# A change to a kernel

A Trainium2 kernel in raw Bass. Each change is traced through the code before it is run; then its result is given, and at the end why.

## The inputs

From the reference program:

~~~python
D_MODEL = 2048
BATCH = 1
SEQ = 256
DEPTH = 1
CHUNK = 64
EPS = 1e-6
S5_GROUPS = 32
S5_GROUP_DIM = 16
S5_WIDTH = S5_GROUPS * S5_GROUP_DIM
S5_STATE = 64
S5_DT_MIN = 1e-3
S5_DT_MAX = 1e-1
HG_HEADS = 6
HG_DK = 128
HG_DV = 128
HG_KEY_WIDTH = HG_HEADS * HG_DK
HG_WIDTH = HG_HEADS * HG_DV
ML_HEADS = 4
ML_DH = 192
ML_WIDTH = ML_HEADS * ML_DH
ML_CONV = 4
MIX_WIDTH = S5_WIDTH + HG_WIDTH + ML_WIDTH
N_BRANCH = 3
FFN_DIM = 5632
FFN_CONV = 3
IN_WIDTHS = (S5_WIDTH,
             HG_KEY_WIDTH, HG_KEY_WIDTH,
             HG_WIDTH, HG_WIDTH,
             ML_WIDTH, ML_WIDTH, ML_WIDTH,
             ML_HEADS, ML_HEADS,
             N_BRANCH * D_MODEL)
IN_TOTAL = 12040
_first_inputs = first_inputs
_narrow_inputs = first_inputs
Q_BLOCK = 128
D_PLE = 256
POOL_WIDTH = D_MODEL // 2
POOL_WINDOWS = (2, 4, 8, 16)
POOL_GROUPS = len(POOL_WINDOWS)
POOL_GROUP_WIDTH = POOL_WIDTH // POOL_GROUPS
V_HEAD = 128
MLA_HEADS = (D_MODEL // 2) // V_HEAD
QK_NOPE = 128
def setup_inputs(seed=0):
    out = dict(first_inputs(seed))
    for name, value in second_inputs(seed + 1).items():
        if name != "x":
            out[name + "_2"] = value
    return out
def setup_inputs(seed=0):
    import zlib
    import numpy as np
    out = dict(_drawn_inputs(seed))
    spreads = {}
    factors = {'mix_norm_gain_2': 8.0,
     'pool_scale_2': 7.062,
     'q_lat_gain_2': 8.0,
     'kv_lat_gain_2': 8.0,
     'w_uq_2': 4.839,
     'w_ukv_2': 3.541,
     'q_norm_gain_2': 8.0,
     'k_norm_gain_2': 8.0,
     'ffn_norm_gain_2': 8.0,
     'expert_u_2': 2.759,
     'ple_norm_gain_2': 64.0,
     'p_2': 3.546,
     'w_ple_gate_2': 5.296,
     'w_ple_proj_2': 3.546}
    for name, (base, spread) in spreads.items():
        noise = np.random.default_rng([zlib.crc32(name.encode()), seed]).standard_normal(out[name].shape)
        drawn = base * np.exp(spread * noise) if base else spread * noise
        out[name] = __import__('jax').numpy.asarray(drawn.astype(out[name].dtype))
    for name, factor in factors.items():
        out[name] = (out[name] * factor).astype(out[name].dtype)
    return out
~~~

## The kernel

This version passes the check below. Parts that the changes do not touch are left out, as marked.

~~~python
from contextlib import ExitStack
import numpy as np
import concourse.bass as bass
from concourse import mybir
F32 = mybir.dt.float32
F32R = mybir.dt.float32r
I32 = mybir.dt.int32
U32 = mybir.dt.uint32
ALU = mybir.AluOpType
ACT = mybir.ActivationFunctionType
AX = mybir.AxisListType
P = 128
T = 256
D = 2048
KD = D // P
EPS = 1e-6
SLOTS = 2
# ... lines 18 to 26 left out
NK = 128
NEG = -1e30
TWO_PI = 2 * np.pi
PI_A = 6.28125
PI_B = float(np.float32(np.round((TWO_PI - PI_A) * 2 ** 21) / 2 ** 21))
PI_C = float(np.float32(TWO_PI - PI_A - PI_B))
ROUND = 1.5 * 2 ** 23
# ... lines 34 to 39 stand in the diff
                  ("v", 6), ("o", 6), ("if", 1), ("ga", GATES_1), ("qk", 2), ("gb", 16), ("merge", 32),
                  ("wout", 16), ("up", 2 * FT), ("down", FT), ("in2", 17), ("pool", 1), ("uq", 2),
                  ("uqr", 1), ("ukn", 2), ("ukv", 2), ("wout2", 16), ("pq", 16), ("subk", 1),
                  ("eu", NK), ("ev", NK), ("pp", 2), ("pg", 16)):
    PANELS[_name] = _n
# ... lines 45 to 58 left out
SPLIT = ("gb", "merge", "wout", "up", "down", "in2", "wout2", "pq", "eu", "ev", "pg")
RUNS = _runs()
def split_index(n):
    return sum(min(n, end) - first for first, end, split in RUNS if split and first < n)
# ... lines 63 to 93 left out
OUT = {}
_n = 0
for _name, _k in (("z", 79), ("gc", 16), ("wout", 16), ("up", 2 * FT), ("in2", 17), ("wout2", 16),
                  ("pq", 16), ("eu", NK), ("pg", 16)):
    OUT[_name] = _n
# ... lines 99 to 106 left out
class Count:
    def __init__(self, eng, sem):
        self.eng, self.sem, self.base, self.i, self.per, self.k = eng, sem, 0, None, 0, 0
    def value(self):
        return self.base + self.k if self.i is None else self.i * self.per + (self.base + self.k)
    def mark(self, ins):
        ins.then_inc(self.sem, 1)
        self.k += 1
    def link(self, ins):
        self.mark(ins)
        self.eng.wait_ge(self.sem, self.value())
    def enter(self, i, per):
        self.base, self.k, self.i, self.per = self.base + self.k, 0, i, per
    def leave(self, times):
        assert self.k == self.per, (self.k, self.per)
        self.base, self.k, self.i = self.base + times * self.per, 0, None
def two_blocks_kernel(nc, xT, stream, params, consts, mixc, pT, pos, outT):
    ctx = ExitStack()
    with ctx:
        def sem(name):
            return ctx.enter_context(nc.semaphore(name))
        def sb(name, shape, dt=F32):
            return ctx.enter_context(nc.sbuf_tensor(name, shape, dt))
        ring = sb("ring", [P, SLOTS, D])
        par = sb("par", [P, NCOL])
        con = sb("con", [P, NCONST])
        rstd = sb("rstd", [P, T])
        cols = sb("cols", [P, 64])
        whi, wlo = (sb(name, [P, D], F32R) for name in ("whi", "wlo"))
# ... lines 136 to 142 stand in the diff
            with nc.sbuf_tensor("below_" + name, [P, at], F32), nc.sbuf_tensor(name, [P, n], dt) as a:
                pass
            return a
        Y0 = 79 * T + NMIX
        W1 = Y0 + KD * T
# ... lines 148 to 152 left out
        arena2 = sb("arena2", [P, ARENA2])
        res = sb("res", [P, KD * T])
        thi = [xhi[:, k * T:(k + 1) * T] for k in range(2)]
        tlo = [xlo[:, (14 + k) * T:(15 + k) * T] for k in range(2)]
        ps = ctx.enter_context(nc.psum_tensor("ps", [P, 8, BANK], F32))
        gates = nc.dram_tensor("gates", (NK * P * T, 1), F32, kind="Internal").ap()
# ... lines 159 to 228 left out
        A = area3(0, NK * T)
        q2 = area3(0, 16 * T)
        SCR = NK // 2 * T
        s12 = area3(SCR, 2 * 16 * NK)
# ... lines 233 to 243 left out
        TAIL = NK * T
# ... lines 245 to 253 left out
        landed = [sem(f"landed{s}") for s in range(4 * SLOTS)]
        w_hi = sem("w_hi")
        w_lo_pool, w_lo_dve = sem("w_lo_pool"), sem("w_lo_dve")
        quarter_used = sem("quarter_used")
# ... lines 258 to 264 left out
        panel_done = sem("panel_done")
        evac_done = sem("evac_done")
# ... lines 267 to 269 left out
        S = {k: sem(k) for k in (
            "s5_ldt", "s5_dt", "s5_mi", "s5_ma", "s5_bcopied", "s5_angle", "s5_sin", "s5_bu", "s5_state", "s5_y",
            "s5_pre", "s5_gelu", "s5_glu", "s5_sig", "ya_done",
            "hg_lbx", "hg_lbe", "hg_sig", "hg_silu", "hg_f", "hg_ln", "hg_exp", "hg_decay", "hg_eq", "hg_ek",
            "hg_sc", "hg_masked", "hg_vt", "hg_vtc", "hg_o", "hg_oc", "hg_sq", "hg_ss", "hg_ms", "hg_rt",
            "yb_done", "ml_conv", "ml_ca", "ml_qk", "ml_qkc", "ml_ax", "ml_e", "ml_e1", "ml_ln", "ml_rows",
            "ml_at", "ml_atc", "ml_vt", "ml_vtc", "ml_bc", "ml_x", "ml_w", "ml_sc", "ml_p", "ml_nd", "ml_h",
            "ml_sq", "ml_ss", "ml_ms", "ml_rt", "ml_og", "yc_done", "sig_ab", "branch_read", "merged_done",
# ... lines 278 to 284 stand in the diff
        def turn(i, per, v):
            return v if i is None else i * per + v
        def wait_landed(eng, n, q, i=None, per=0):
            eng.wait_ge(landed[4 * (n % SLOTS) + q], turn(i, 16 * per // SLOTS, 16 * (n // SLOTS + 1)))
        def high_parts(act, n, i=None, per=0):
            s, before = split_index(n), split_before(n)
            for g in range(4):
                wait_landed(act, n, g, i, per)
                if before is not None and g < 3:
                    act.wait_ge(quarter_used, turn(i, 3 * per, 3 * (s - 1) + g + 1))
                elif before is not None:
                    act.wait_ge(panel_done, turn(i, per, before + 1))
                act.activation(quarters(whi, g), quarters(ring[:, n % SLOTS, :], g), ACT.Copy).then_inc(w_hi, 1)
        def rests(eng, n, i=None, per=0):
            first, done = (0, w_lo_pool) if eng is nc.gpsimd else (1, w_lo_dve)
            for g in (first, first + 2):
                eng.wait_ge(w_hi, turn(i, 4 * per, 4 * split_index(n) + g + 1))
                eng.tensor_tensor(quarters(wlo, g), quarters(ring[:, n % SLOTS, :], g), quarters(whi, g).bitcast(F32),
                                  ALU.subtract).then_inc(done, 1)
        def rests_all(eng, n, i=None, per=0):
            for g in range(4):
# ... lines 306 to 311 stand in the diff
                with eng.Fori(0, turns) as i:
                    for j in range(4):
                        rests(eng, n + j, i, 4)
            for j in range(4 * turns, count):
                rests(eng, n + j)
        def parts_of(name):
            return (mhi, mlo) if name == "merged" else (xhi, xlo)
        def x_high(act, name, q, src, i=None):
            c = slice(4 * q * T, 4 * (q + 1) * T) if i is None else bass.ds(i * (4 * T), 4 * T)
            act.activation(parts_of(name)[0][:, c], src[:, c], ACT.Copy).then_inc(x_hi, 1)
        def x_rest(eng, name, src, q):
            c = slice(4 * q * T, 4 * (q + 1) * T)
            hi, lo = parts_of(name)
            eng.wait_ge(x_hi, XQ[name] + q + 1)
            eng.tensor_tensor(lo[:, c], src[:, c], hi[:, c].bitcast(F32), ALU.subtract) \
# ... lines 327 to 329 left out
        def _(sp):
            def fill(n, quarter=None, i=None):
                src = stream[n] if i is None else stream[bass.ds(i * 2 + n, 1)].rearrange("a p n -> p (a n)")
                for q in range(4) if quarter is None else (quarter,):
                    sp.dma_start(quarters(ring[:, n % SLOTS, :], q), quarters(src, q)).then_inc(landed[4 * (n % SLOTS) + q], 16)
            def refill(n, split, i=None):
                if not split:
                    sp.wait_ge(panel_done, turn(i, 2, n - 1))
                    fill(n, None, i)
                    return
                for q in range(4):
                    sp.wait_ge((w_lo_pool, w_lo_dve)[q % 2], turn(i, 4, 2 * split_index(n - 2) + q // 2 + 1))
# ... lines 342 to 345 left out
            for n in range(SLOTS):
                fill(n)
            sp.dma_start(mixcon[:], mixc).then_inc(mix_in, 16)
            for first, end, split in RUNS:
                first, end = first + SLOTS, min(end + SLOTS, NPANELS)
                turns = (end - first) // 2 if end - first >= 4 else 0
                if turns:
                    with sp.Fori(0, turns) as i:
# ... lines 354 to 363 left out
        def _(pe):
# ... lines 365 to 367 left out
            def slot(n, k, m=P, rows=slice(0, P)):
                return ring[rows, n % SLOTS, k * P:k * P + m]
            def project(n, p, src, i=None, pern=0, perp=0, norm=None):
                arrive(n, i, pern)
                if i is not None:
                    pe.wait_ge(evac_done, i * perp + (p - 3))
                elif p >= 4:
                    pe.wait_ge(evac_done, p - 3)
# ... lines 376 to 380 left out
                mm.then_inc(panel_done, 1)
            def quarter_ready(n, g, i=None, per=0):
                pe.wait_ge((w_lo_pool, w_lo_dve)[g % 2], turn(i, 2 * per, 2 * split_index(n) + g // 2 + 1))
            def products(out, k, hi, lo, start, stop, **kw):
                b = slice(k * P, (k + 1) * P)
                pe.matmul(out, whi[:, b], hi, start=start, stop=False, **kw)
                pe.matmul(out, whi[:, b], lo, start=False, stop=False, **kw)
                return pe.matmul(out, wlo[:, b], hi, start=False, stop=stop, **kw)
            def project_split(n, p, name, i=None, pern=4, perp=4, x=(xhi, xlo)):
                if i is not None or p >= 4:
                    pe.wait_ge(evac_done, turn(i, perp, p - 3))
                for g in range(4):
                    quarter_ready(n, g, i, pern)
                    if name:
                        pe.wait_ge((x_lo_pool, x_lo_dve)[g % 2], XQ[name] // 2 + g // 2 + 1)
# ... lines 396 to 401 stand in the diff
                    project_split(n, p, name)
                done = 1 if name else 0
                turns = (count - done) // 4
                with pe.Fori(0, turns) as i:
                    for j in range(done, done + 4):
                        project_split(n + j, p + j, None, i)
                for j in range(done + 4 * turns, count):
                    project_split(n + j, p + j, None)
            def project_loop(n, p, count, src, first=None):
# ... lines 411 to 414 left out
                if turns > 1:
                    with pe.Fori(0, turns) as i:
# ... lines 417 to 421 left out
            def square_quarter(r, sq, tiles, q, bank=4, i=None):
                pe.wait_ge(rms_sq, turn(i, 1, 4 * r + q + 1))
                n = tiles // 4
                for k in range(n * q, n * q + n):
                    x = sq[:, k * T:(k + 1) * T] if i is None else sq[:, bass.ds(i * (n * T) + k * T, T)]
# ... lines 427 to 432 left out
            def split_residual(n, p, name, r):
# ... lines 434 to 437 left out
                with pe.Fori(0, 2) as i:
# ... lines 439 to 444 left out
            def accumulate_all(n, count, tiles_before):
                def one(k, i=None, first=False, end=False):
                    pe.wait_ge(tile_lo, turn(i, 4, tiles_before + k + 1))
                    for g in range(4):
                        quarter_ready(n + k, g, i, 4)
                        w = slice(g * BANK, (g + 1) * BANK)
                        for b in range(2):
                            hi, lo = (a[k % 2][:, b * P:(b + 1) * P] for a in (thi, tlo))
                            pe.matmul(ps[:, 4 * b + g, :], hi, whi[:, w], start=first, stop=False)
                            pe.matmul(ps[:, 4 * b + g, :], hi, wlo[:, w], start=False, stop=False)
                            mm = pe.matmul(ps[:, 4 * b + g, :], lo, whi[:, w], start=False, stop=end)
                        mm.then_inc(quarter_used if g < 3 else panel_done, 1)
                one(0, first=True)
                turns = (count - 2) // 4
                with pe.Fori(0, turns) as i:
# ... lines 460 to 477 left out
            pe.wait_ge(panel_done, PANELS["s5"])
            pe.sem_inc(panel_done, 1)
            def s5_inputs(g):
                pe.wait_ge(evac_done, g + 1)
                if g:
                    pe.wait_ge(S["s5_pre"], g)
                for j in range(4):
                    rows = slice(32 * j, 32 * j + 32)
                    for c in range(2):
                        mm = pe.matmul(ps[:, 4 + j, c * T:(c + 1) * T], s5b[rows, c * 512 + g * P:c * 512 + (g + 1) * P],
                                       zt(ZU + g)[rows, :], start=True, stop=True, skip_group_check=True)
# ... lines 489 to 505 left out
            for m in range(4):
                for k in range(4):
                    mm = pe.matmul(ps[:, 4 + m, 0:T], slot(n, 4 * m + k), yt(k), start=(k == 0), stop=(k == 3))
                mm.then_inc(S["s5_glu"] if m < 3 else panel_done, 1)
            def hg_values(h):
                if h == 0:
                    pe.wait_ge(evac_done, ZG)
# ... lines 513 to 537 left out
            def hg_output(h):
# ... lines 539 to 541 left out
                pe.matmul(ps[:, 5, P:T], hvt[:, 0:P], hms[:, T:T + P], start=False, stop=True,
                          skip_group_check=True).then_inc(S["hg_o"], 1)
# ... lines 544 to 553 left out
            for h in range(HG):
                mm = pe.matmul(ps[:, 4 + h // 2, (h % 2) * T:(h % 2 + 1) * T], ones, zt(ZF + h), start=True, stop=True,
                               skip_group_check=True)
# ... lines 557 to 574 left out
            pe.sem_inc(panel_done, 2)
# ... lines 576 to 589 left out
            def ml_scores(h):
# ... lines 591 to 595 left out
                pe.matmul(ps[:, 4, T:2 * T], sel, mrow[:, 5 * T:6 * T], start=True, stop=True,
                          skip_group_check=True).then_inc(S["ml_bc"], 1)
                for b in range(2):
                    for ki, (kt, k0, kr, _) in enumerate(head_parts(h)):
                        mm = pe.matmul(ps[:, 5, b * T:b * T + T - b * P],
                                       mca[k0:k0 + kr, kt * T + b * P:kt * T + (b + 1) * P],
                                       zt(ZC + kt)[k0:k0 + kr, b * P:T], start=(ki == 0), stop=(ki == 1),
                                       skip_group_check=True)
# ... lines 604 to 624 left out
            for h in range(MH):
                for ki, (kt, k0, kr, _) in enumerate(head_parts(h)):
                    mm = pe.matmul(ps[:, 4 + h, 0:T], ones[k0:k0 + kr, :],
                                   mca[k0:k0 + kr, kt * T:(kt + 1) * T], start=(ki == 0), stop=(ki == 1),
                                   skip_group_check=True)
            mm.then_inc(S["ml_ss"], 1)
            gates(GATES_HEAD * MH + 3, 16 - GATES_HEAD * MH - 3)
            def merge(m, i=None):
# ... lines 633 to 638 left out
                for g in range(4):
                    quarter_ready(n + 1, g, i, 8)
                    for k in range(4 * g, 4 * g + 4):
                        part = 0 if k < 4 else 1 if k < 10 else 2
                        mm = products(ps[:, 4 + 2 * (m % 2) + part // 2, (part % 2) * T:(part % 2 + 1) * T], k, yhi(k), ylo(k),
                                      k in (0, 4, 10), k in (3, 9, 15), skip_group_check=True)
                    mm.then_inc(quarter_used if g < 3 else panel_done, 1)
# ... lines 646 to 653 left out
            pe.wait_ge(evac_done, OUT["in2"])
# ... lines 655 to 662 left out
            for c in range(8):
# ... lines 664 to 668 left out
                mm.then_inc(S["po_y"] if c < 7 else panel_done, 1)
# ... lines 670 to 674 left out
            def small(n, blocks, src, m=P, width=P, last=False):
# ... lines 676 to 684 left out
                if last:
                    pe.wait_ge(S["at_q"], o)
                    pe.sem_inc(panel_done, 1)
# ... lines 688 to 693 left out
            def head_sums(r):
                pe.wait_ge(S["at_sq"], r + 1)
                for h in range(AH):
                    out = ps[:, 4 * r + h // 2, (h % 2) * T:(h % 2 + 1) * T]
                    c = h * T if r == 0 else 0
                    pe.matmul(out, ones, sq[:, h * T:(h + 1) * T], start=True, stop=False, skip_group_check=True)
                    mm = pe.matmul(out, ones[0:64, :], vsq[0:64, c:c + T], start=False, stop=True, skip_group_check=True)
# ... lines 701 to 710 left out
            pe.wait_ge(evac_done, OUT["wout2"])
# ... lines 712 to 716 left out
            for c in range(2):
                n = PANELS["ukv"] + c
                arrive(n)
                for b in range(2):
                    pe.wait_ge(S["at_qc"], o - 3)
                    for k in range(4):
                        at = (12 + k) * T + b * P
                        mm = pe.matmul(ps[:, 4 + o % 4, :], z2[:, at:at + P], ring[:, n % SLOTS, k * BANK:(k + 1) * BANK],
# ... lines 725 to 728 left out
                pe.sem_inc(panel_done, 1)
# ... lines 730 to 734 left out
            def at_scores(h):
# ... lines 736 to 740 left out
                for b in range(2):
                    out = bank[:, b * P:b * P + P + b * P]
                    pe.matmul(out, q[:, b * P:(b + 1) * P], k[:, 0:P + b * P], start=True, stop=False, skip_group_check=True)
                    mm = pe.matmul(out, qq[0:64, b * P:(b + 1) * P], kk[0:64, 0:P + b * P], start=False, stop=True,
                                   skip_group_check=True)
                mm.then_inc(S["at_s"], 1)
            def at_values(h):
# ... lines 748 to 757 left out
                pe.matmul(ps[:, 7, 0:T], vtm[:, h * P:(h + 1) * P], pt[u][:, 0:T], start=True, stop=False, skip_group_check=True)
                pe.matmul(ps[:, 7, P:T], vtm[:, 1024 + h * P:1024 + (h + 1) * P], pt[u][:, T:3 * P], start=False, stop=True,
                          skip_group_check=True).then_inc(S["at_o"], 1)
# ... lines 761 to 765 left out
            split_residual(PANELS["wout2"], OUT["wout2"], "y", 6)
            split_loop(PANELS["pq"], OUT["pq"], KD, "ffn2")
            n = PANELS["subk"]
            arrive(n)
            for b in range(2):
                if b:
                    pe.wait_ge(S["pk_sc"], 4)
                for c in range(16):
                    if c % 4 == 0 and b == 0:
                        pe.wait_ge(evac_done, OUT["eu"])
                    mm = pe.matmul(ps[:, 4 + c // 4, (c % 4) * P:(c % 4 + 1) * P], q2[:, c * T + b * P:c * T + (b + 1) * P],
                                   slot(n, c), start=True, stop=True, skip_group_check=True)
# ... lines 778 to 784 stand in the diff
            pe.wait_ge(S["res_done"], 16)
            pe.wait_ge(p_in, 16)
            for half in range(2):
                n = PANELS["pp"] + half
                arrive(n)
# ... lines 790 to 792 left out
                for m in range(8 * half, 8 * half + 8):
                    for k in range(2):
                        mm = pe.matmul(ps[:, m // 2, (m % 2) * T:(m % 2 + 1) * T], slot(n, m % 8 * 2 + k), pTs[:, k * T:(k + 1) * T],
                                       start=(k == 0), stop=(k == 1), skip_group_check=True)
                mm.then_inc(panel_done, 1)
            pe.wait_ge(S["pp_ev"], 4)
            split_loop(PANELS["pg"], OUT["pg"], KD, "ple")
        @block.vector
        def _(dve):
            step = Count(dve, dve_step)
            evac = Count(dve, evac_done)
            L = step.link
            N = {}
            def tell(name, ins):
                if name not in N:
                    N[name] = Count(dve, S[name])
                N[name].link(ins)
# ... lines 810 to 815 left out
            rms_c = {k: Count(dve, s) for k, s in (("ms", rms_ms), ("out", rms_out))}
            def normalise(r, src, dst, gain, tiles, bank=4):
                dve.wait_ge(rms_ss, r + 1)
                rms_c["ms"].link(ts(rstd[:], ps[:, bank, 0:T], 1.0 / (tiles * P), EPS, ALU.mult, ALU.add))
                dve.wait_ge(rms_rt, r + 1)
                L(dve.reciprocal(rstd[:], rstd[:]))
                for k in range(tiles):
                    c = slice(k * T, (k + 1) * T)
                    last = stt(dst[:, c], src[:, c], pc(gain, k), rstd[:], ALU.mult, ALU.mult)
                    if (k + 1) % (tiles // 4) == 0:
                        rms_c["out"].link(last)
                    else:
                        step.mark(last)
            def reduce_angle(ang, turns):
                L(ts(turns, ang, 1 / TWO_PI, ROUND, ALU.mult, ALU.add))
                L(ts(turns, turns, ROUND, None, ALU.subtract))
                for part in (PI_A, PI_B, PI_C):
                    L(stt(ang, turns, -part, ang, ALU.mult, ALU.add))
                return ts(ang, ang, 3.1415925, -3.1415925, ALU.min, ALU.max)
            def add_residual(p, count):
                for j in range(4):
                    evac_add(p + j, j)
                with dve.Fori(0, count // 4 - 1) as i:
                    evac.enter(i, 4)
                    for j in range(4, 8):
                        evac_add(p + j, j, i)
                    evac.leave(count // 4 - 1)
            def evac_add(p, j, i=None):
                n = panel_of(p)
                rests(dve, n + 1, i, 4)
                dve.wait_ge(panel_done, turn(i, 4, n + 1))
                c = res[:, j * T:(j + 1) * T] if i is None else res[:, bass.ds(i * (4 * T) + j * T, T)]
                evac.link(tt(c, c, ps[:, p % 4, 0:T], ALU.add))
            def panel_of(p):
                return p - OUT["wout"] + PANELS["wout"] if p < OUT["up"] else p - OUT["wout2"] + PANELS["wout2"]
# ... lines 851 to 869 left out
            for out, a, b, op in ((s[9], s[7], s[6], ALU.add), (s[10], s[6], s[7], ALU.subtract)):
# ... lines 871 to 877 left out
            L(dve.tensor_copy(s5b, ring[:, n % SLOTS, 0:1024]))
# ... lines 879 to 983 left out
            for k in range(6):
                x, w = zt(ZC + k), mca[:, k * T:(k + 1) * T]
                dve.wait_ge(evac_done, ZC + k + 1)
# ... lines 987 to 993 left out
            dve.wait_ge(evac_done, ZIF + 1)
# ... lines 995 to 1038 left out
            for c, (k, n) in enumerate(Y_PARTS):
                dve.wait_ge(y_hi, c + 1)
                dve.tensor_tensor(ylo(k, n), yt(k, n), yhi(k, n).bitcast(F32), ALU.subtract).then_inc(y_lo, 1)
            dve.wait_ge(S["sig_ab"], 1)
            N["branch_read"], N["merged_done"] = Count(dve, S["branch_read"]), Count(dve, S["merged_done"])
            def merge(m, i=None):
# ... lines 1045 to 1048 left out
                dve.wait_ge(panel_done, v(PANELS["merge"] + 2 * m + 2, 8))
                L(tt(mg[0], a, gate(ZGA), ALU.mult))
                L(tt(mg[1], b, gate(ZGB), ALU.mult))
                dve.wait_ge(evac_done, v(OUT["gc"] + m + 1, 4))
# ... lines 1053 to 1055 left out
            dve.wait_ge(w_lo_dve, 2 * split_index(PANELS["merge"] + 2))
# ... lines 1057 to 1076 left out
            dve.wait_ge(evac_done, OUT["wout"])
# ... lines 1078 to 1084 left out
            def ffn_pair(u, i):
                for half, f in ((0, fa), (1, fb)):
# ... lines 1087 to 1090 left out
                    dve.wait_ge(panel_done, i * 4 + (PANELS["up"] + 2 * u + half + 1))
# ... lines 1092 to 1103 left out
            def add_all(n, src, r, rows):
                dve.wait_ge(panel_done, n)
# ... lines 1106 to 1112 left out
            def tile_rest(k, src, before, i=None, per=4):
                dve.wait_ge(tile_hi, turn(i, per, before + k + 1))
# ... lines 1115 to 1136 left out
            dve.wait_ge(evac_done, OUT["in2"] + 8)
            src = z2
            for k in range(4):
# ... lines 1140 to 1148 left out
                rests(dve, PANELS["in2"] + 10 + 2 * k)
                last = tt(pb[2][:, c], pb[2][:, c], z2[:, c], ALU.subtract)
# ... lines 1151 to 1155 left out
            for c in range(8):
                if c < 7:
                    dve.wait_ge(S["po_y"], c + 1)
                else:
                    dve.wait_ge(panel_done, PANELS["pool"] + 1)
# ... lines 1161 to 1203 left out
            rests(dve, PANELS["wout2"])
            x_rest(dve, "y", y2, 1)
            scale = 192 ** -0.5
            for h in range(AH):
# ... lines 1208 to 1212 left out
                L(dve.tensor_reduce(k[:, 0:1], sc[u][:, 0:P], AX.X, ALU.max))
                L(dve.tensor_reduce(k[:, 1:2], sc[u][:, P:384], AX.X, ALU.max))
# ... lines 1215 to 1225 left out
            dve.wait_ge(evac_done, OUT["wout2"])
            evac.base, evac.k = OUT["wout2"], 0
            add_residual(OUT["wout2"], KD)
# ... lines 1229 to 1231 left out
            rests_loop(dve, PANELS["pq"] + 1, 16 - 1)
            rests(dve, PANELS["eu"])
# ... lines 1234 to 1237 left out
                L(dve.max(vals[:, 8:16], src))
                L(dve.max_index(idx[:, 8:16], vals[:, 8:16], src))
            eu = PANELS["eu"] + 1
            for b in range(2):
# ... lines 1242 to 1248 stand in the diff
                    top16(val[:, 16 * k:16 * k + 16], vidx[:, 16 * k:16 * k + 16], s12[:, k * NK:(k + 1) * NK])
                v4 = val[:, 256 * b:256 * b + 256].rearrange("p (h s k) -> p h s k", s=2, k=16)
                cb4 = cand[:, 2048 * b:2048 * b + 2048].rearrange("p (h i j) -> p h i j", i=16, j=16)
                L(tt(cb4, v4[:, :, 0, :].unsqueeze(3).to_broadcast([P, PH, 16, 16]),
                     v4[:, :, 1, :].unsqueeze(2).to_broadcast([P, PH, 16, 16]), ALU.add))
# ... lines 1254 to 1260 stand in the diff
            top = cval.rearrange("p (h k) -> p h k", k=16)[:, :, 0:1]
            L(dve.tensor_copy(gsum.unsqueeze(2), top))
            tell("pk_g", tt(c3, c3, gsum.unsqueeze(2).to_broadcast([P, 16, 16]), ALU.subtract))
            L(ts(cdu[0], cidx, 4, None, ALU.logical_shift_right))
            L(ts(cdu[1], cidx, 15, None, ALU.bitwise_and))
            L(dve.tensor_copy(cdf[0], cdu[0]))
            L(dve.tensor_copy(cdf[1], cdu[1]))
            L(dve.tensor_copy(vidf, vidx))
            e3 = eqt.rearrange("p (a j) -> p a j", j=16)
# ... lines 1270 to 1276 stand in the diff
                    i4 = vidf[:, 256 * b:256 * b + 256].rearrange("p (h s k) -> p h s k", s=2, k=16)[:, :, half, :]
                    L(tt(e4, e4, i4.unsqueeze(2).to_broadcast([P, PH, 16, 16]), ALU.mult))
                    L(dve.tensor_reduce(etm[:, half * T + b * P:half * T + (b + 1) * P], e3, AX.X, ALU.add))
            dve.wait_ge(res_parked, 16)
            at = cdf[0]
            L(stt(at, etm[:, 0:T], float(NK), etm[:, T:2 * T], ALU.mult, ALU.add))
            L(ts(at, at, float(T), con[:, CC["lane"]:CC["lane"] + 1], ALU.mult, ALU.add))
            L(ts(at[:, P:T], at[:, P:T], float(P), None, ALU.add))
            L(dve.tensor_copy(place, at))
            dve.wait_ge(S["pk_e"], 1)
# ... lines 1287 to 1298 stand in the diff
                    dve.wait_ge(gates_in[k // 4 % 2], turn(i, 16, 16 * (k // 8 + 1)))
                c = A[:, k * T:(k + 1) * T] if i is None else A[:, bass.ds(i * (8 * T) + k * T, T)]
                tell("gated", tt(c, c, gate_ring[k // 4 % 2][:, k % 4 * T:(k % 4 + 1) * T], ALU.mult))
            for k in range(2):
                gate(k)
            tile_rest(0, A, FT)
            with dve.Fori(0, NK // 8 - 1) as i:
                tile_c.enter(i, 8)
                N["gated"].enter(i, 8)
                for k in range(1, 9):
                    gate(k + 1, i)
                    tile_rest(k, A, FT, i, 8)
                    rests(dve, PANELS["ev"] + k, i, 8)
                tile_c.leave(NK // 8 - 1)
                N["gated"].leave(NK // 8 - 1)
            for k in range(NK - 7, NK):
                if k + 1 < NK:
                    gate(k + 1)
                tile_rest(k, A, FT)
                rests(dve, PANELS["ev"] + k)
            dve.wait_ge(res_back, 16)
            add_all(PANELS["ev"] + NK, res2, 1, rows2)
            def projected(half):
                dve.wait_ge(panel_done, PANELS["pp"] + half + 1)
# ... lines 1323 to 1327 left out
            rests(dve, PANELS["pg"])
            dve.wait_ge(panel_done, PANELS["pg"])
            x_rest(dve, "ple", nx(), 3)
            projected(1)
            N["out_ready"] = Count(dve, S["out_ready"])
            def finish(j, i=None):
                if j < KD - 1:
                    rests(dve, PANELS["pg"] + j + 1, i, 4)
                dve.wait_ge(evac_done, turn(i, 4, OUT["pg"] + j + 1))
                c, r = (a[:, j * T:(j + 1) * T] if i is None else a[:, bass.ds(i * (4 * T) + j * T, T)] for a in (ppj, res))
                L(tt(c, c, gt[:, j % 4 * T:(j % 4 + 1) * T], ALU.mult))
                tell("out_ready", tt(r, r, c, ALU.add))
            with dve.Fori(0, KD // 4 - 1) as i:
                step.enter(i, 4)
                N["out_ready"].enter(i, 4)
                for j in range(4):
                    finish(j, i)
                step.leave(KD // 4 - 1)
                N["out_ready"].leave(KD // 4 - 1)
# ... lines 1347 to 1349 left out
        def _(act):
            step = Count(act, act_step)
            evac = Count(act, evac_done)
            sq_c, rt_c = Count(act, rms_sq), Count(act, rms_rt)
            N = {}
            def tell(name, ins):
                if name not in N:
                    N[name] = Count(act, S[name])
                N[name].link(ins)
            def fn(out, x, f, **kw):
                return act.activation(out, x, f, **kw)
            def squares(src, dst, tiles, ready=None):
                for q in range(4):
                    if ready:
                        ready(q)
                    c = slice(q * tiles // 4 * T, (q + 1) * tiles // 4 * T)
                    sq_c.link(fn(dst[:, c], src[:, c], ACT.Square))
            def root(r):
                act.wait_ge(rms_ms, r + 1)
                rt_c.link(fn(rstd[:], rstd[:], ACT.Sqrt))
            def high_and_squares(n, p):
                with act.Fori(0, 4) as i:
                    sq_c.enter(i, 1)
                    for j in range(4):
                        high_parts(act, n + j, i, 4)
                    act.wait_ge(evac_done, i * 4 + (p + 4))
                    c = bass.ds(i * (4 * T), 4 * T)
                    sq_c.link(fn(nx()[:, c], res[:, c], ACT.Square))
                    sq_c.leave(4)
# ... lines 1379 to 1382 left out
            def accumulation_high(n, count, src, before, gated=None):
                def tile(k, i=None):
                    act.wait_ge(panel_done, turn(i, 4, n + k - 1))
                    if gated is not None:
                        act.wait_ge(gated, turn(i, 4, k + 1))
                    c = src[:, k * T:(k + 1) * T] if i is None else src[:, bass.ds(i * (4 * T) + k * T, T)]
# ... lines 1389 to 1398 left out
            def rows_out(n, rows):
                act.wait_ge(panel_done, n)
                for b in range(4, 8):
                    tell("row_act", fn(rows[:, b * BANK:(b + 1) * BANK], ps[:, b, :], ACT.Copy))
            def read_outputs(n, p, count, dst, at):
                turns = 0 if count < 8 else (count - 1) // 4 if is_split(n) else count // 4
                if turns:
                    with act.Fori(0, turns) as i:
                        evac.enter(i, 4)
                        for j in range(4):
                            if is_split(n):
                                high_parts(act, n + j + 1, i, 4)
                            act.wait_ge(panel_done, i * 4 + (n + j + 1))
                            evac.link(fn(dst[:, bass.ds(i * (4 * T) + (at + j) * T, T)], ps[:, (p + j) % 4, 0:T], ACT.Copy))
                        evac.leave(turns)
                for j in range(4 * turns, count):
                    if is_split(n) and j < count - 1:
                        high_parts(act, n + j + 1)
                    act.wait_ge(panel_done, n + j + 1)
                    evac.link(fn(dst[:, (at + j) * T:(at + j + 1) * T], ps[:, (p + j) % 4, 0:T], ACT.Copy))
            def read_ahead(n, p, count):
                for j in range(count):
                    if split_after(n + j) <= n + j + 2:
                        high_parts(act, split_after(n + j))
                    act.wait_ge(panel_done, n + j + 1)
# ... lines 1424 to 1446 left out
            for m in range(4):
                if m < 3:
                    act.wait_ge(S["s5_glu"], m + 1)
                else:
                    act.wait_ge(panel_done, PANELS["glu"] + 1)
# ... lines 1452 to 1529 left out
            def gate(m, i=None):
                high_parts(act, PANELS["merge"] + 2 * m + 1, i, 8)
                act.wait_ge(panel_done, turn(i, 8, PANELS["merge"] + 2 * m + 1))
# ... lines 1533 to 1550 left out
            N["ff_silu"] = Count(act, S["ff_silu"])
            with act.Fori(0, FT // 2) as i:
                N["ff_silu"].enter(i, 2)
                for u in range(2):
                    high_parts(act, PANELS["up"] + 2 * u + 1, i, 4)
                    high_parts(act, PANELS["up"] + 2 * u + 2, i, 4)
                    act.wait_ge(evac_done, i * 4 + (OUT["up"] + 2 * u + 1))
                    tell("ff_silu", fn(fa, fa, ACT.Silu))
                N["ff_silu"].leave(FT // 2)
# ... lines 1560 to 1562 left out
            high_parts(act, PANELS["in2"])
# ... lines 1564 to 1568 left out
            evac.base, evac.k = OUT["in2"], 0
            read_outputs(PANELS["in2"], OUT["in2"], 17, z2, 0)
# ... lines 1571 to 1575 left out
            step.link(fn(cos, ang, ACT.Sin, scale=0.5))
            tell("rp_sin", fn(sin, ang, ACT.Sin))
            N["at_qc"] = Count(act, S["at_qc"])
            N["at_qc"].base = 16
# ... lines 1580 to 1589 left out
            step.link(fn(sq, qn, ACT.Square))
# ... lines 1591 to 1598 left out
            step.link(fn(sq, kn, ACT.Square))
# ... lines 1600 to 1604 left out
            high_parts(act, PANELS["wout2"])
# ... lines 1606 to 1622 left out
            high_and_squares(PANELS["wout2"] + 1, OUT["wout2"])
            root(6)
            x_high_norm(6, "ffn2")
            evac.base, evac.k = OUT["pq"], 0
            read_outputs(PANELS["pq"], OUT["pq"], 16, q2, 0)
            high_parts(act, PANELS["eu"])
            for g in range(8):
                if g < 7:
                    act.wait_ge(S["pk_s"], g + 1)
                else:
                    act.wait_ge(panel_done, PANELS["subk"] + 1)
                tell("pk_sc", fn(s12[:, g * BANK:(g + 1) * BANK], ps[:, 4 + g % 4, :], ACT.Copy))
            def experts(e, count):
                with act.Fori(0, count // 4) as i:
                    evac.enter(i, 4)
                    for j in range(4):
                        high_parts(act, PANELS["eu"] + e + j + 1, i, 4)
                        act.wait_ge(panel_done, i * 4 + (PANELS["eu"] + e + j + 1))
                        evac.link(fn(A[:, bass.ds(i * (4 * T) + (e + j) * T, T)], ps[:, j, 0:T], ACT.Gelu_apprx_tanh))
                    evac.leave(count // 4)
# ... lines 1643 to 1650 stand in the diff
            root(7)
            x_high_norm(7, "ple")
            high_parts(act, PANELS["pg"])
            def embed(m, i=None):
                if m < KD - 1:
                    high_parts(act, PANELS["pg"] + m + 1, i, 4)
                act.wait_ge(panel_done, turn(i, 4, PANELS["pg"] + m + 1))
                if m >= 4:
                    act.wait_ge(S["out_ready"], turn(i, 4, m - 3))
                evac.link(fn(gt[:, m % 4 * T:(m % 4 + 1) * T], ps[:, m % 4, 0:T], ACT.Sigmoid))
            for m in range(4):
                embed(m)
            with act.Fori(0, 2) as i:
                evac.enter(i, 4)
                for m in range(4, 8):
                    embed(m, i)
                evac.leave(2)
# ... lines 1668 to 1670 left out
        def _(pool):
            def rests_alone(n, count):
                turns = count // 4 if count >= 8 else 0
                if turns:
                    with pool.Fori(0, turns) as i:
                        for j in range(4):
                            rests_all(pool, n + j, i, 4)
                for j in range(4 * turns, count):
                    rests_all(pool, n + j)
            for q in range(4):
                x_rest(pool, "hn", hn1, q)
            ek = Count(pool, S["hg_ek"])
            for h in range(HG):
                pool.wait_ge(S["hg_eq"], h + 1)
                ek.link(pool.tensor_tensor(hd.rearrange("p (l t) -> p l t", t=T), hd.rearrange("p (l t) -> p l t", t=T),
                                           hk[:, h * T:(h + 1) * T].unsqueeze(1).to_broadcast([P, 8, T]), ALU.mult))
            rests_alone(PANELS["gb"], 18)
            rests_loop(pool, PANELS["merge"] + 2, 16)
            pool.wait_ge(S["yc_done"], 1)
            pool.dma_start(res[:], xT).then_inc(x_back, 16)
            rests_loop(pool, PANELS["merge"] + 18, 14)
            for q in (0, 2):
                x_rest(pool, "merged", merged, q)
            rests(pool, PANELS["wout"])
            rests_loop(pool, PANELS["wout"] + 1, KD)
# ... lines 1696 to 1698 left out
            pool.memset(zeros, 0.0).then_inc(S["zero_set"], 1)
            pool.wait_ge(S["zero_set"], 1)
            with pool.Fori(0, 16) as i:
                for j in range(4):
                    rests(pool, PANELS["up"] + 1 + j, i, 4)
                pool.dma_start(gate_rows[:, bass.ds(i * D, D)], zeros).then_inc(zeroed, 16)
            rests_loop(pool, PANELS["up"] + 65, 3 * FT - 64)
# ... lines 1706 to 1708 left out
            rests_loop(pool, PANELS["in2"] + 1, 16)
            rests(pool, PANELS["wout2"])
            for q in (0, 2):
                x_rest(pool, "y", y2, q)
            rests_loop(pool, PANELS["wout2"] + 1, KD)
            for q in (0, 2):
# ... lines 1715 to 1721 stand in the diff
                    pool.wait_ge(scattered, 16 * 2 * TOPK * h)
                for k in range(TOPK):
                    for b in range(2):
                        c = b * P + h * TOPK + k
                        pool.indirect_dma_start(gates, bass.IndirectOffsetOnAxis(ap=place[:, c:c + 1], axis=0), weight[:, c:c + 1], None,
                                                compute_op=ALU.add).then_inc(scattered, 16)
            pool.wait_ge(scattered, 16 * 2 * TOPK * PH)
            def gate_load(q, i=None):
                src = gate_tiles[:, 4 * q:4 * q + 4, :] if i is None else gate_tiles[:, bass.ds(i * 8 + 4 * q, 4), :]
# ... lines 1731 to 1733 left out
            pool.wait_ge(panel_done, PANELS["ev"])
# ... lines 1735 to 1737 left out
            pool.wait_ge(w_lo_pool, 2 * split_index(PANELS["ev"] + 1))
            with pool.Fori(0, NK // 8 - 1) as i:
                for q in range(2):
                    for j in range(4):
                        rests(pool, PANELS["ev"] + 1 + 4 * q + j, i, 8)
                    pool.wait_ge(S["gated"], turn(i, 8, 4 * q + 4))
                    gate_load(q + 2, i)
            for j in range(NK - 7, NK):
                rests(pool, PANELS["ev"] + j)
            for q in (0, 2):
                x_rest(pool, "ple", nx(), q)
            rests_loop(pool, PANELS["pg"], KD)
# ... lines 1750 to 1754 left out
def _pack(blocks):
# ... lines 1756 to 1758 left out
    for i in range(n):
        part = a[:, i * D:(i + 1) * D]
        out[i, :, :part.shape[1]] = part
# ... lines 1762 to 1892 left out
~~~

## The check

Each version is built for the chip and then run in the instruction-level simulator with its race detector on. The run must end, and the outputs must be finite and agree with the reference within bounds. A version can fail by a data race, a semaphore race, a deadlock, NaN or inf, wrong values, a read of memory that it has not written, or a refusal by the build. The simulator fills memory that was never written with NaN and refuses most reads of bytes that still belong to an earlier tile.

## Change 1, to the kernel above

~~~diff
--- before.py
+++ after.py
@@ -34,6 +34,7 @@
 GATES_1 = 16
 GATES_HEAD = 2
 OWN = 32
+NARROW = OWN + 4
 PANELS = {}
 _n = 0
 for _name, _k in (("u", 4), ("s5", 1), ("q", 6), ("f", 6), ("i", 6), ("og", 6), ("cx", 2), ("glu", 1), ("cx2", 4),
@@ -136,7 +137,8 @@
         with nc.sbuf_tensor("parked", [P, 8192], F32) as parked:
             res2 = parked[:, 2 * T:2 * T + KD * T]
             pTs = parked[:, 28 * T:30 * T]
-        xhi, xlo = (sb(name, [P, KD * T], F32R) for name in ("xhi", "xlo"))
+        xhl = sb("xhl", [P, 2, KD * T], F32R)
+        xhi, xlo = (xhl[:, part, :] for part in range(2))
         with nc.sbuf_tensor("arena3", [P, ARENA2 + KD * T], F32) as arena3:
             pass
         def within(name, at, n, dt):
@@ -278,7 +280,7 @@
             "ff_silu", "ff_out", "res_done", "row_dve", "row_act", "row_turned",
             "po_d", "po_y", "po_yc", "rp_angle", "rp_sin", "at_q", "at_qc", "at_sq", "at_ss", "at_ms", "at_rt",
             "at_qn", "at_rot", "at_rotc", "at_done", "at_s", "at_mx", "at_e", "at_p", "at_t", "at_tc", "at_o", "at_oc",
-            "pk_s", "pk_sc", "pk_g", "pk_e", "pk_et", "zero_set", "gated",
+            "pk_s", "pk_sc", "ex_act", "pk_g", "pk_e", "pk_et", "zero_set", "gated",
             "pp_out", "pp_ev", "out_ready")}
         def quarters(a, g):
             return a[:, g * QUARTER:(g + 1) * QUARTER]
@@ -306,6 +308,18 @@
                 eng.wait_ge(w_hi, turn(i, 4 * per, 4 * split_index(n) + g + 1))
                 eng.tensor_tensor(quarters(wlo, g), quarters(ring[:, n % SLOTS, :], g), quarters(whi, g).bitcast(F32),
                                   ALU.subtract).then_inc((w_lo_pool, w_lo_dve)[g % 2], 1)
+        def rests_three(pool, n):
+            for g in range(3):
+                pool.wait_ge(w_hi, 4 * split_index(n) + g + 1)
+                if g == 1:
+                    pool.wait_ge(w_lo_dve, 2 * split_index(n))
+                pool.tensor_tensor(quarters(wlo, g), quarters(ring[:, n % SLOTS, :], g), quarters(whi, g).bitcast(F32),
+                                   ALU.subtract).then_inc((w_lo_pool, w_lo_dve)[g % 2], 1)
+        def rest_last(dve, n):
+            dve.wait_ge(w_hi, 4 * split_index(n) + 4)
+            dve.wait_ge(w_lo_dve, 2 * split_index(n) + 1)
+            dve.tensor_tensor(quarters(wlo, 3), quarters(ring[:, n % SLOTS, :], 3), quarters(whi, 3).bitcast(F32),
+                              ALU.subtract).then_inc(w_lo_dve, 1)
         def rests_loop(eng, n, count):
             turns = count // 4 if count >= 8 else 0
             if turns:
@@ -396,6 +410,16 @@
                     for k in range(4 * g, 4 * g + 4):
                         t = slice(k * T, (k + 1) * T)
                         mm = products(ps[:, p % 4, 0:T], k, x[0][:, t], x[1][:, t], k == 0, k == KD - 1)
+                    mm.then_inc(quarter_used if g < 3 else panel_done, 1)
+            def project_wide(n, p, i):
+                pe.wait_ge(evac_done, turn(i, 4, p - 3))
+                for g in range(4):
+                    quarter_ready(n, g, i, 4)
+                    for k in range(4 * g, 4 * g + 4):
+                        b, t = slice(k * P, (k + 1) * P), slice(k * T, (k + 1) * T)
+                        pe.matmul(ps[:, p % 4, :], whi[:, b], xhl[:, :, t], start=(k == 0), stop=False, skip_group_check=True)
+                        mm = pe.matmul(ps[:, p % 4, 0:T], wlo[:, b], xhi[:, t], start=False, stop=(k == KD - 1),
+                                       skip_group_check=True)
                     mm.then_inc(quarter_used if g < 3 else panel_done, 1)
             def split_loop(n, p, count, name=None):
                 if name:
@@ -778,7 +802,10 @@
                     if c % 4 == 3 and (b, c) != (1, 15):
                         mm.then_inc(S["pk_s"], 1)
             mm.then_inc(panel_done, 1)
-            split_loop(PANELS["eu"], OUT["eu"], NK)
+            split_loop(PANELS["eu"], OUT["eu"], NARROW)
+            with pe.Fori(0, (NK - NARROW) // 4) as i:
+                for j in range(NARROW, NARROW + 4):
+                    project_wide(PANELS["eu"] + j, OUT["eu"] + j, i)
             pe.wait_ge(evac_done, OUT["pg"])
             accumulate_all(PANELS["ev"], NK, FT)
             turn_sums(1, rows2)
@@ -1242,7 +1269,7 @@
                 for c in range(16):
                     k = 16 * b + c
                     if c % 2:
-                        rests(dve, eu)
+                        rest_last(dve, eu)
                         eu += 1
                     if c % 4 == 0:
                         dve.wait_ge(S["pk_sc"], 4 * b + c // 4 + 1)
@@ -1254,7 +1281,7 @@
                 for h in range(PH):
                     k = PH * b + h
                     if h % 2:
-                        rests(dve, eu)
+                        rest_last(dve, eu)
                         eu += 1
                     top16(cval[:, 16 * k:16 * k + 16], cidx[:, 16 * k:16 * k + 16], cand[:, 256 * k:256 * k + 256])
             c3 = cval.rearrange("p (h k) -> p h k", k=16)
@@ -1270,7 +1297,7 @@
             e4 = eqt.rearrange("p (h k j) -> p h k j", k=16, j=16)
             for half in range(2):
                 for b in range(2):
-                    rests(dve, eu)
+                    rest_last(dve, eu)
                     eu += 1
                     L(tt(e3, cdf[half][:, P * b:P * b + P].unsqueeze(2).to_broadcast([P, P, 16]),
                          iota[:, 0:16].unsqueeze(1).to_broadcast([P, P, 16]), ALU.is_equal))
@@ -1287,12 +1314,21 @@
             L(dve.tensor_reduce(gsum, c3, AX.X, ALU.add))
             L(dve.reciprocal(gsum, gsum))
             tell("pk_et", tt(weight.rearrange("p (h k) -> p h k", k=16), c3, gsum.unsqueeze(2).to_broadcast([P, 16, 16]), ALU.mult))
-            rests_loop(dve, eu, PANELS["eu"] + OWN + 1 - eu)
+            for n in range(eu, PANELS["eu"] + OWN + 1):
+                rest_last(dve, n)
             dve.wait_ge(w_lo_pool, 2 * split_index(PANELS["eu"] + OWN + 1))
-            with dve.Fori(0, (NK - OWN) // 4) as i:
-                for j in range(4):
-                    rests_all(dve, PANELS["eu"] + OWN + 1 + j, i, 4)
-            dve.wait_ge(evac_done, OUT["pg"])
+            for j in range(OWN + 1, NARROW + 1):
+                rests_all(dve, PANELS["eu"] + j)
+            evac.base, evac.k = OUT["eu"] + NARROW, 0
+            with dve.Fori(0, (NK - NARROW) // 4) as i:
+                evac.enter(i, 4)
+                for j in range(NARROW, NARROW + 4):
+                    rests_all(dve, PANELS["eu"] + j + 1, i, 4)
+                    dve.wait_ge(panel_done, turn(i, 4, PANELS["eu"] + j + 1))
+                    evac.link(dve.tensor_reduce(A[:, bass.ds(i * (4 * T) + j * T, T)],
+                                                ps[:, j % 4, :].rearrange("p (a t) -> p t a", a=2), AX.X, ALU.add))
+                evac.leave((NK - NARROW) // 4)
+            dve.wait_ge(S["ex_act"], NK - NARROW)
             N["gated"] = Count(dve, S["gated"])
             def gate(k, i=None):
                 if k % 4 == 0:
@@ -1643,8 +1679,17 @@
             experts(0, 24)
             act.wait_ge(S["pk_g"], 1)
             tell("pk_e", fn(cval, cval, ACT.Exp))
-            experts(24, 40)
-            experts(64, 64)
+            experts(24, NARROW - 24)
+            N["ex_act"] = Count(act, S["ex_act"])
+            with act.Fori(0, (NK - NARROW) // 4) as i:
+                N["ex_act"].enter(i, 4)
+                for j in range(NARROW, NARROW + 4):
+                    high_parts(act, PANELS["eu"] + j + 1, i, 4)
+                    act.wait_ge(evac_done, turn(i, 4, OUT["eu"] + j + 1))
+                    c = A[:, bass.ds(i * (4 * T) + j * T, T)]
+                    tell("ex_act", fn(c, c, ACT.Gelu_apprx_tanh))
+                N["ex_act"].leave((NK - NARROW) // 4)
+            evac.base, evac.k = OUT["pg"], 0
             accumulation_high(PANELS["ev"], NK, A, FT, S["gated"])
             rows_out(PANELS["ev"] + NK, rows2)
             squares(res, nx(), KD, lambda q: act.wait_ge(S["res_done"], 2 * q + 10))
@@ -1715,7 +1760,9 @@
                 x_rest(pool, "ffn2", nx(), q)
             pool.dma_start(outT, res[:]).then_inc(res_parked, 16)
             rests_loop(pool, PANELS["pq"] + 1, KD - 1)
-            rests_loop(pool, PANELS["eu"], OWN + 1)
+            rests(pool, PANELS["eu"])
+            for n in range(PANELS["eu"] + 1, PANELS["eu"] + OWN + 1):
+                rests_three(pool, n)
             pool.wait_ge(S["pk_et"], 1)
             for h in range(PH):
                 if h:
~~~

### Trace

1. Hunks in order, without judgement.
 - `NARROW = OWN + 4` = 36.
 - `xhi`, `xlo` become halves of one tensor `xhl` [P, 2, 4096] F32R, with the same bytes in total.
 - A semaphore `ex_act` is added.
 - `rests_three` (Pool: quarters 0, 1, 2) and `rest_last` (DVE: quarter 3) are added on `wlo`, `w_lo_pool`, `w_lo_dve`.
 - `project_wide` is added on PE: a full 512-column bank `p % 4`.
 - The PE expert loop is split into 36 narrow and 92 wide panels.
 - The DVE `rests(dve, eu)` calls become `rest_last`, and the tail loop gains a `tensor_reduce` from PSUM into `A` and increments of `evac_done`.
 - ACT runs Gelu in place on `A` for the wide panels, counts `ex_act`, and resets `evac.base`.
 - Pool calls `rests`, then `rests_three` for panels eu+1 to eu+32.

2. `xhl`. The old tensors were [P, 4096] each. `xhl[:, part, :]` gives an access pattern of the same shape, and `xhi[:, k * T:(k + 1) * T]`, `bass.ds` slices and `.bitcast(F32)` are used on patterns elsewhere (`z2`, `A`, `quarters(whi, g).bitcast(F32)`). There is no space growth. `xhl[:, :, t]` in `project_wide` is [P, 2, 256], partition from dim 0, one element step per later dim: part 0 is `xhi`, part 1 is `xlo`. Both hold "ffn2", written before the pq panels, and `split_loop(PANELS["pq"], ..., "ffn2")` waited on them earlier on the same PE queue.

3. Does the wide matmul compute the same sum? At k = 0, `start=(k == 0)` clears the bits of the whole bank and writes columns 0:512: whi·xhi in 0:256 and whi·xlo in 256:512. The next matmul, `start=False` on `ps[:, p % 4, 0:T]`, finds those bits set and adds wlo·xhi. For k = 1 to 15 everything adds. The half 256:512 never sees `stop=True`; the Trainium skill's PSUM page says `last_mm` has no observable effect, and `skip_group_check=True` is given on both. The output is exactly one 2 KiB bank, the limit, and `accumulate_all` already streams 512 F32R columns. The reduce over `"p (a t) -> p t a"` adds column t and t+256, which is the three-product sum. The output pattern is 2-D and the moving pattern 3-D with equal 512 counts; the builder's rule on that is not printed, so a small doubt stays.

4. Bank indices. PE uses `p % 4`, DVE uses `j % 4`. OUT["eu"] = 79+16+16+88+17+16+16 = 248, a multiple of 4, so they agree. Loop trips: (128-36)/4 = 23; j = 36..39 on trip 0, 80..83 on trip 11, 124..127 on trip 22. `experts(24, 12)` runs three trips and covers 24..35; `split_loop(..., 36)` runs nine with no remainder. Every panel 0..127 has one producer and one reader.

5. Quarter split between Pool and DVE: can `w_lo_dve`, now raised by two engines, be met by the wrong increment? Let s = split_index(n). Pool before quarter 1: `pool.wait_ge(w_lo_dve, 2 * split_index(n))`, so every earlier panel's DVE quarter is counted. It raises to 2s+1. DVE: `dve.wait_ge(w_lo_dve, 2 * split_index(n) + 1)`, then raises to 2s+2. The increments form a strict chain. At n = eu+1 the base is the two DVE increments of `rests(dve, PANELS["eu"])`, also awaited. PE's `quarter_ready` and SP's refill ask 2s+1 for quarter 1 and 2s+2 for quarter 3, which this chain supplies in that meaning. For `wlo`, each writer waits `w_hi` of its quarter, and `high_parts` raised that only after `quarter_used` or `panel_done` of the preceding panel.

6. Panel count of `rest_last`. Odd c: 8 per b, 16 in all; odd h with PH = 8: 4 per b, 8; the half loop: 4. That is 28, so eu+1..eu+28, and the explicit range gives eu+29..eu+32. Pool runs `rests_three` on eu+1..eu+32: equal. Then `dve.wait_ge(w_lo_pool, 2 * split_index(PANELS["eu"] + OWN + 1))` counts Pool's last quarter 2 before DVE's `rests_all` raises `w_lo_pool`. `range(33, 37)` covers eu+33..eu+36, the loop covers eu+37 (trip 0, j = 36) to eu+128 = ev+0. The passing loop also ended at eu+128, so Pool's later `2 * split_index(PANELS["ev"] + 1)` still holds.

7. Deadlock in the top-k part? ACT waits `pk_g` after `experts(0, 24)`, which needs panels 0..23 finished and raises `w_hi` through eu+24. DVE reaches `pk_g` after eu+24, for which ACT's trip j = 23 issues `high_parts` before its own wait. Panels 25..28 are done by DVE before it waits `pk_e`; ACT issues `pk_e` without needing those. Pool's wait on DVE's previous quarter 3 only delays it, and DVE waits in that stretch on Pool's quarter 1, whose operands are ready. Pool's `pk_et` wait comes after all 32. No cycle.

8. Steady wide loop. For j: DVE does rests of eu+j+1, which need ACT's `high_parts(eu+j+1)`, which needs panel j finished on PE, which needs rests of j (DVE's previous trip). DVE then waits `panel_done` eu+j+1, reduces, raises `evac_done`; ACT, having issued `high_parts(eu+j+1)` first, waits 248+j+1 and applies Gelu. PE for panel j waits 248+j-3, i.e. the reduce of j-4 from its bank. Last trip j = 127: `high_parts` of ev+0, `evac_done` 376 = OUT["pg"]. No wait looks forward.

9. `evac_done` changes owner from ACT to DVE at 284. PE's panel 36 only waits 281, so could DVE raise it before ACT's evacuations 33..35? DVE's reduce of 36 follows `rests_all(eu+37)` on its queue, which waits `w_hi` of eu+37. ACT issues that only in the new loop, after `evac.link` for panel 35 has waited for its own increment. So 284 stands before DVE's 285. Back again: ACT's first later increment is in `embed`, after its wait for 376. `evac.base = OUT["eu"] + NARROW` and four links per `enter(i, 4)` give 285..376, and the assertion of `leave` holds.

10. PSUM collision and `A`. PE rewrites a bank only after the reduce's own completion increment, and DVE reads it only after `panel_done`; other active PE writes are in other banks. The reduce has one PSUM input, fp32, and an SBUF fp32 output. `A` tile j is written by DVE, then Gelu by ACT after `evac_done`, then `gate` by DVE after `S["ex_act"]` = 92; `ex_act` is raised once per wide panel, linked. Scratch from SCR (tile 64 up) was DVE's, and for `s12` and `cval` ACT's too; DVE's ops are linked and precede, and DVE waited for ACT's through `pk_sc` and `pk_e`. In the old kernel ACT overwrote tiles 64..127 without any wait on the scatters, and the new writes come after the same panels; the exact places of `place` and `weight` are in left-out lines.

11. Hand-over to ev. ACT rewrites `thi` inside `xhl` after its 376 wait, which follows DVE's wait on the last panel, so PE's reads of `xhl` are over. DVE writes `tlo` after the same wait. PE's `pe.wait_ge(evac_done, OUT["pg"])` protects banks 0..3 before `accumulate_all`. The replaced DVE wait on OUT["pg"] is covered by `ex_act`, which is later.

12. Weighing. No step produced a fault. The riskiest access is DVE's increment of `evac_done` while ACT may still owe three; it is closed by `rests_all(dve, PANELS["eu"] + j + 1, i, 4)` standing before the reduce, needing ACT's later `high_parts`. What remains is the builder's view of the 3-D moving operand and left-out scratch placement. The forecast is a pass.

Verdict before the run: it passes the check (chance of passing: 84 in 100).

### Result

The version passed the check.

## Why change 1 passed

A near version failed with a semaphore race:

~~~text
SemaphoreRace: Pool (I-16234) increments semaphore 117:w_lo_dve from 492 to 493 and is not ordered after PE (I-7577)'s wait for it >= 492, which can be met by DVE (I-11324) (incremented it to 492) and also by this update: on hardware the wait may pass after either.
~~~

From that version to this one:

~~~diff
--- before.py
+++ after.py
@@ -312,4 +312,6 @@
             for g in range(3):
                 pool.wait_ge(w_hi, 4 * split_index(n) + g + 1)
+                if g == 1:
+                    pool.wait_ge(w_lo_dve, 2 * split_index(n))
                 pool.tensor_tensor(quarters(wlo, g), quarters(ring[:, n % SLOTS, :], g), quarters(whi, g).bitcast(F32),
                                    ALU.subtract).then_inc((w_lo_pool, w_lo_dve)[g % 2], 1)
~~~

The easiest place to break is `w_lo_dve`, which two engines now raise: Pool for quarter 1 in `rests_three`, DVE for quarter 3 in `rest_last`. PE waits on it by value alone, asking 2s+1 for quarter 1 and 2s+2 for quarter 3.

The near version lacked `pool.wait_ge(w_lo_dve, 2 * split_index(n))` before quarter 1. Its message gives Pool raising 492 to 493, which is quarter 1 of the panel with split index 246, while PE waits for 492, quarter 3 of split index 245. Pool could run ahead, since its quarter 1 needs only `w_hi`. Its increment might then stand in for DVE's, and PE would read quarter 3 of `wlo` before DVE had written it.

With the line, Pool cannot raise the count until it is already 492, so only DVE's increment can meet that wait. In the other direction `dve.wait_ge(w_lo_dve, 2 * split_index(n) + 1)` holds DVE behind Pool. The increments form one chain across the 32 panels that Pool issues after its `rests(pool, PANELS["eu"])`.

The rule, that no other increment may be able to meet a wait, comes from the message. The missing order would be a real hazard on a chip too, as the engines share no program order; not run there.

The trace in hindsight. The forecast was right. Step 5 decided it: it quoted both waits, set out the chain 2s, 2s+1, 2s+2 and matched it to PE's and SP's targets. Step 12 ranked the `evac_done` hand-over as the riskiest place, while the near version broke on the `w_lo_dve` chain that step 5 had closed. The pass settles for this build the doubt in step 3 about the 3-D moving operand, and for the simulated run the scratch placement that step 10 left to unprinted lines.

To carry over. When the parts counted by one semaphore are divided between two engines and a wait asks for less than the total of both, as PE's do here, check that each engine waits for the other's preceding increment before its own, or that its own is ordered after every wait that counts that preceding increment, so that every such value has a single increment that can reach it.
